# A change to a kernel

A Trainium2 kernel in raw Bass. Each change is traced through the code before it is run; then its result is given, and at the end why.

## The inputs

From the reference program:

~~~python
D_MODEL = 1024
BATCH = 1
SEQ = 512
DEPTH = 1
CHUNK = 64
Q_BLOCK = 128
CONV_DIM = D_MODEL // 2
CONV_WIDTH = 3
N_HEADS = 8
NOPE_DIM = 64
ROPE_DIM = 32
V_DIM = 64
Q_LORA = 384
KV_LORA = 256
ROPE_THETA = 10000.0
D_FF = 2816
PLE_DIM = 256
EPS = 1e-6
QK_DIM = NOPE_DIM + ROPE_DIM
SPLIT_SIZES = (CONV_DIM, CONV_DIM, CONV_DIM, Q_LORA, KV_LORA, ROPE_DIM, D_MODEL, D_MODEL)
N_IN = CONV_DIM * 3 + Q_LORA + KV_LORA + ROPE_DIM + 2 * D_MODEL
DEPTH_2 = 2
N_A_LAYERS = DEPTH_2 // 2
N_B_LAYERS = DEPTH_2 - N_A_LAYERS
MEM_LEN = 256
MEM_HEADS = 4
MEM_HEAD_DIM = 64
MEM_W = MEM_HEADS * MEM_HEAD_DIM
MIX_W = D_MODEL
MAIN_W = MIX_W - MEM_W
GLA_HEADS = 4
GLA_DV = MAIN_W // GLA_HEADS
GLA_DK = GLA_DV // 2
GLA_RANK = 16
GLA_GATE_NORM = 16.0
GLA_CHUNK = 16
NSA_HEADS = 12
NSA_GROUPS = 4
NSA_HEAD_DIM = MAIN_W // NSA_HEADS
NSA_REP = NSA_HEADS // NSA_GROUPS
CMP_BLOCK = 32
CMP_STRIDE = 16
CMP_HIDDEN = 128
SEL_BLOCK = 64
SEL_TOPK = 16
WINDOW = 512
Q_BLOCK_2 = 64
def setup_inputs(seed=0):
    out = dict(first_inputs(seed))
    for name, value in second_inputs(seed + 1).items():
        if name != "x":
            out[name + "_2"] = value
    return out
def setup_inputs(seed=0):
    import zlib
    import numpy as np
    out = dict(_drawn_inputs(seed))
    spreads = {}
    factors = {'g_q_lat': 8.0,
     'g_kv_lat': 7.558,
     'b_ffn_conv': 7.341,
     'mem_2': 2.972,
     'norm_mix_2': 8.0,
     'norm_mem_2': 8.0,
     'w_mem_kv_2': 2.954,
     'norm_ffn_2': 8.0,
     'conv_b_2': 8.0,
     'gla_w_gate_up_2': 4.158,
     'gla_b_gate_2': 37.217,
     'gla_out_norm_2': 8.0,
     'kv_norm_2': 24.841,
     'cmp_pos_2': 32.265,
     'cmp_b1_2': 176.815,
     'cmp_b2_2': 200.0,
     'rel_bias_2': 12.988,
     'final_norm_2': 22.89}
    for name, (base, spread) in spreads.items():
        noise = np.random.default_rng([zlib.crc32(name.encode()), seed]).standard_normal(out[name].shape)
        drawn = base * np.exp(spread * noise) if base else spread * noise
        out[name] = jnp.asarray(drawn.astype(out[name].dtype))
    for name, factor in factors.items():
        out[name] = (out[name] * factor).astype(out[name].dtype)
    return out
~~~

## The kernel

This version passes the check below. Parts that the changes do not touch are left out, as marked.

~~~python
from contextlib import ExitStack
import numpy as np
import concourse.bass as bass
from concourse import mybir
P = 128
S = 512
TT = S // P
D = 1024
KD = D // P
EPS = 1e-6
NEG = -1e30
CONV = 512
KC_ = CONV // P
# ... lines 14 to 18 left out
F_DIM = 2816
KF_ = F_DIM // P
# ... lines 21 to 31 left out
RING = 4
RAW = 2
UNIT = 1024
# ... lines 35 to 40 left out
WIDE = 3
# ... lines 42 to 53 left out
    units, at = [], UNIT
# ... lines 55 to 61 left out
def _cols(w, first, n=P):
    out = []
    for k in range(-(-w.shape[0] // P)):
        b = np.zeros((P, P), np.float32)
        rows = w[k * P:(k + 1) * P, first:first + n]
# ... lines 67 to 71 left out
def weight_units(a):
    u = []
    def tiles(w, firsts, n=P):
        u.extend(_pack([b for f in firsts for b in _cols(w, f, n)]))
    def spread(cols_, order=range(KD)):
        u.extend(_pack([c[k] for k in order for c in cols_[:WIDE]] + sum(cols_[WIDE:], [])))
# ... lines 78 to 93 left out
    at = 3 * CONV
# ... lines 95 to 152 left out
    at, where = 0, {}
# ... lines 154 to 170 left out
        at = COL[name] + shift
# ... lines 172 to 194 left out
        at = COL[f"pos{i}"]
        out[:, at:at + LP] = a["cmp_pos_2"][i].reshape(LP, P).T
        at = COL[f"w2_{i}"]
# ... lines 198 to 213 left out
def rows(a):
# ... lines 215 to 240 left out
    sums, masks = [(t > i) | (i == P - 1)], [np.eye(P)]
# ... lines 242 to 272 left out
    def did(self, ins, sem, wait=True):
# ... lines 274 to 280 left out
    def at(self, sem):
        n = self.n.get(sem, 0)
        if self.loop is None:
            return n
        i, start, per = self.loop
        return i * per[sem] + n if sem in per else n
# ... lines 287 to 289 left out
        _, start, per = self.loop
        for sem, n in self.n.items():
# ... lines 292 to 295 left out
def build_program(nc, weights, x_t, p_t, mem_t, cols, rws, positions, rel, wgate, consts, chunk, buckets,
# ... lines 297 to 304 left out
    whi = fix("whi", [P, RING, UNIT], F32R)
    wlo = fix("wlo", [P, RING, UNIT], F32R)
    h = fix("h", [P, KD, S])
    x_at = base[0]
    xhi = fix("xhi", [P, KD, S], F32R)
    xlo = fix("xlo", [P, KD, S], F32R)
    col = fix("col", [P, N_COL])
    row = fix("row", [P, N_ROW])
# ... lines 313 to 332 left out
    def put(name, shape, at, dt=F32):
# ... lines 334 to 337 left out
    fhi = put("fhi", [P, KF_, S], 0, F32R)
    flo = put("flo", [P, KF_, S], 44 * KB, F32R)
# ... lines 340 to 361 left out
    y_d = nc.alloc_sbuf_tensor_at("y_d", [P, KD, S], F32, offset=x_at + 16 * KB)
# ... lines 363 to 412 left out
    acc = ctx.enter_context(nc.psum_tensor("acc", [P, 4, S], F32))
# ... lines 414 to 437 left out
    sem = {n: ctx.enter_context(nc.semaphore(n)) for n in names}
    loaded = [ctx.enter_context(nc.semaphore(f"w_loaded{j}")) for j in range(RING)]
    in_x = [ctx.enter_context(nc.semaphore(f"in_x{j}")) for j in range(4)]
    mark = {}
# ... lines 442 to 477 left out
    class Plan:
# ... lines 479 to 503 left out
        def bank(self, item):
            return (item + self.shift) % 4
# ... lines 506 to 517 left out
        before, (a0, a1) = c["latest"], place(c, k)
# ... lines 519 to 523 left out
        before, x = c["held"], c["items"][e][j]
# ... lines 525 to 533 left out
    def _(sp):
# ... lines 535 to 544 left out
        for j in range(RAW, RING):
            sp.wait_ge(sem["w_split"], j - RAW + 1)
            load(j, j)
        with sp.Fori(1, N_UNITS // RING) as i:
            for j in range(RING):
                sp.wait_ge(sem["w_split"], i * RING + (j - RAW + 1))
                load(i * RING + j, j)
        for unit in range(N_UNITS // RING * RING, N_UNITS):
            sp.wait_ge(sem["w_split"], unit - RAW + 1)
# ... lines 554 to 559 left out
    def _(pool):
        def split(unit, j, turn, used):
            pool.wait_ge(loaded[j], turn)
            if used is not None:
                pool.wait_ge(sem["w_used"], used)
            pool.sem_inc(sem["w_open"], 1)
            nc.gpsimd.tensor_scalar(whi[:, j, :], wraw[:, j % RAW, :], 1.0, 1.0, ALU.mult, ALU.mult).then_inc(sem["w_hi"], 1)
            pool.wait_ge(sem["w_hi"], unit + 1)
            nc.gpsimd.tensor_tensor(wlo[:, j, :], wraw[:, j % RAW, :], plain(whi[:, j, :]),
                                    ALU.subtract).then_inc(sem["w_split"], 1)
        def split_part(j, part, hi, lo, at):
            nc.gpsimd.tensor_scalar(whi[:, j, part], wraw[:, j, part], 1.0, 1.0, ALU.mult, ALU.mult).then_inc(sem[hi], 1)
# ... lines 572 to 598 left out
        def add_squares(made, first, last):
            for k in range(first, last):
# ... lines 601 to 604 left out
                else:
                    pool.wait_ge(sem["ss_added"], made + k)
                    ins = nc.gpsimd.tensor_tensor(sqsum[:, :], sqsum[:, :], of, ALU.add)
                ins.then_inc(sem["ss_added"], 1)
        def normalise(plan, s):
            for c, j in [(c, j) for c in plan.couples for j in range(TT)]:
                pool.wait_ge(sem["r_ready"], (c["item"] + 2 * j) // 2 + 1)
                for e in range(2):
                    x = c["items"][e][j]
                    p_ = s[:, 2 * c["slot"] + e, x["off"]:x["off"] + x["n"]]
                    r = stat[:, c["slot"], 2, 2 * j + e:2 * j + e + 1]
# ... lines 616 to 623 left out
        splits(RAW, U_LATENT + RING - 1)
        normalise(plan_a, s_a)
        splits(U_LATENT + RING - 1, U_UP0 + WIDE)
        add_squares(SQ_UP0, 0, KD // 2)
        splits(U_UP0 + WIDE, U_UP0 + WIDE + 1)
        add_squares(SQ_UP0, KD // 2, KD)
        splits(U_UP0 + WIDE + 1, U_GLA + WIDE)
        add_squares(SQ_GLA, 0, KD // 2)
        splits(U_GLA + WIDE, U_GLA + WIDE + 1)
        add_squares(SQ_GLA, KD // 2, KD)
        splits(U_GLA + WIDE + 1, U_MEMORY + RING - 1)
# ... lines 635 to 639 left out
        for pair in range(2):
# ... lines 641 to 643 left out
            nc.gpsimd.tensor_tensor(xlo[:, 6 + pair, :], mo[:, pair, :], plain(xhi[:, 6 + pair, :]), ALU.subtract)\
                .then_inc(sem["mo_ready"], 1)
        splits(U_MEMORY + RING - 1, U_BRANCH - 2)
# ... lines 647 to 659 left out
    def _(pe):
        t = 0
        un = 0
        xs = 0
# ... lines 664 to 666 left out
        def bank(tile, n=S, p=P):
            return acc[0:p, tile % 4, 0:n]
# ... lines 669 to 672 left out
        def again(count):
            pe.wait_ge(sem["acc_free"], t - 2)
            for _ in range(count):
                nc.tensor.matmul(bank(t - 3), fhi[:, 0, 0:P], fhi[:, 1, :], start=True, stop=True)
        def open_tile(tile, turn=None):
            if turn is not None:
                pe.wait_ge(sem["acc_free"], turn)
            elif tile >= 4:
                pe.wait_ge(sem["acc_free"], tile - 3)
        def three(o, a_hi, a_lo, b_hi, b_lo, start, stop, begins=False, done=None):
            m = nc.tensor.matmul(o, a_hi, b_hi, start=start, stop=False)
            if begins:
                m.then_inc(sem["w_used"], 1)
            nc.tensor.matmul(o, a_lo, b_hi, start=False, stop=False)
            m = nc.tensor.matmul(o, a_hi, b_lo, start=False, stop=stop)
            if done is not None:
                m.then_inc(done, 1)
        def spread(x_hi, x_lo, arrivals=None, between=None, order=range(KD), begun=(), apart=0, early=None):
            nonlocal t, un
            if arrivals is None:
                arrivals = {k: xs + k + 1 for k in range(KD)}
            for turn, k in enumerate(order):
                if between and k in between:
                    between[k]()
                if k in arrivals:
                    pe.wait_ge(sem["x_ready"], arrivals[k])
                for m in range(WIDE):
                    if (turn, m) in begun:
                        continue
                    if turn == 0 and m >= apart:
                        open_tile(t + m - apart)
                    piece = turn * WIDE + m
                    if early and piece in early:
                        pe.wait_ge(sem["w_first"], early[piece])
                    elif piece % 8 == 0 or (early and piece in (2 * WIDE, 12)):
                        pe.wait_ge(sem["w_split"], un + 1)
                    slot, c = un % RING, piece % 8 * P
                    three(sc[:, m, :] if m < apart else bank(t + m - apart), whi[:, slot, c:c + P], wlo[:, slot, c:c + P], x_hi[:, k, :],
                          x_lo[:, k, :], turn == 0, turn == KD - 1, piece % 8 == 0 and un > 0,
# ... lines 712 to 717 stand in the diff
            for m in range(tiles):
                open_tile(t)
                for k in range(kts):
                    if piece % 8 == 0:
                        pe.wait_ge(sem["w_split"], un + 1)
                    if m == 0 and k < fresh and (late is None or k == 0 or k > late):
                        pe.wait_ge(sem["x_ready"], xs + (k if late is None else max(k, late)) + 1)
                    if between and (m, k) in between:
                        between[m, k]()
                    slot, c = un % RING, piece % 8 * P
                    three(bank(t, n), whi[:, slot, c:c + P], wlo[:, slot, c:c + P], x_hi[:, k, 0:n],
                          x_lo[:, k, 0:n], k == 0, k == kts - 1, piece % 8 == 0 and un > 0,
                          sem["acc_ready"] if k == kts - 1 else
                          sem["x_free"] if release and m == tiles - 1 else None)
                    piece += 1
                    if piece % 8 == 0 or (m == tiles - 1 and k == kts - 1):
# ... lines 734 to 736 left out
        def hidden(j):
            nonlocal t
            open_tile(t)
            for k in range(LP):
                m = nc.tensor.matmul(bank(t, NG * NCMP), w1[:, 2 * j + k // 8, k % 8 * P:(k % 8 + 1) * P], zw[j][:, k, :],
                                     start=k == 0, stop=k == LP - 1)
            m.then_inc(sem["acc_ready"], 1)
            t += 1
        def led(x_hi, x_lo, kts, tiles):
            nonlocal t, un
            order = [(m, k) for k in range(kts) for m in range(WIDE)] + [(m, k) for m in range(WIDE, tiles) for k in range(kts)]
            for piece, (m, k) in enumerate(order):
                if k == 0:
                    open_tile(t + m)
                if m == 0:
                    pe.wait_ge(sem["x_ready"], xs + k + 1)
                if piece % 8 == 0:
                    pe.wait_ge(sem["w_split"], un + 1)
                slot, c = un % RING, piece % 8 * P
                three(bank(t + m), whi[:, slot, c:c + P], wlo[:, slot, c:c + P], x_hi[:, k, :], x_lo[:, k, :],
                      k == 0, k == kts - 1, piece % 8 == 0, sem["acc_ready"] if k == kts - 1 else None)
                un += piece % 8 == 7
            t += tiles
        def stationary_loop(x_hi, x_lo, turns, groups=4, kts=KD, fresh=None):
            nonlocal t, un
            per = -(-kts // 8)
            assert groups % 4 == 0
            with pe.Fori(0, turns) as i:
                for m in range(groups):
                    open_tile(t + m, i * groups + (t + m - 3))
                    for k in range(kts):
                        unit = m * per + k // 8
                        if k % 8 == 0:
                            pe.wait_ge(sem["w_split"], i * (groups * per) + (un + unit + 1))
                        if fresh and m == 0 and k in fresh:
                            pe.wait_ge(sem["x_ready"], fresh[k])
                        slot, c = (un + unit) % RING, k % 8 * P
                        three(bank(t + m), whi[:, slot, c:c + P], wlo[:, slot, c:c + P], x_hi[:, k, :],
                              x_lo[:, k, :], k == 0, k == kts - 1, k % 8 == 0,
                              sem["acc_ready"] if k == kts - 1 else None)
            t += turns * groups
            un += turns * groups * per
        def moving(x_hi, x_lo, kts, n, tiles=TT, release=False):
            nonlocal t, un
            per = UNIT // n
            for k in range(kts):
                if k % per == 0:
                    pe.wait_ge(sem["w_split"], un + 1)
                slot, c = un % RING, k % per * n
                for i in range(tiles):
                    if k == 0:
                        open_tile(t + i)
                    a = slice(i * P, (i + 1) * P)
                    three(bank(t + i, n), x_hi[:, k, a], x_lo[:, k, a], whi[:, slot, c:c + n],
                          wlo[:, slot, c:c + n], k == 0, k == kts - 1, k % per == 0 and i == 0,
                          sem["acc_ready"] if k == kts - 1 else
                          sem["x_free"] if release and i == tiles - 1 else None)
                if k % per == per - 1 or k == kts - 1:
                    un += 1
            t += tiles
        def narrow(o, w, width, done):
            strips = P // width
            for k in range(KD):
                g = k % strips
                m = nc.tensor.matmul(o[g * width:(g + 1) * width, :], w[:, k, :], h[:, k, :], start=k < strips,
                                     stop=k >= KD - strips, skip_group_check=True)
            m.then_inc(done, 1)
        def half_moving(half):
            nonlocal t, un
            for i in range(2):
                open_tile(t + i)
            for k in range(KD):
                if k % 4 == 0:
                    pe.wait_ge(sem["w_split"], un + k // 4 + 1)
                slot, c = (un + k // 4) % RING, k % 4 * 256
                for i in range(2):
                    a = slice((2 * half + i) * P, (2 * half + i + 1) * P)
                    three(bank(t + i, 256), xhi[:, k, a], xlo[:, k, a], whi[:, slot, c:c + 256],
                          wlo[:, slot, c:c + 256], k == 0, k == KD - 1, half and k % 4 == 0 and i == 0,
                          sem["acc_ready"] if k == KD - 1 else None)
            un += 2 * half
            t += 2
        def sum_features(n, tiles=TT, last=None, meanwhile=None):
            nonlocal bc, ss
# ... lines 821 to 828 left out
            for i in range(tiles):
                m = nc.tensor.matmul(pv[:, i:i + 1], sqsum[:, i * P:(i + 1) * P], ones[:, 0:1],
                                     start=last is None or i == 0, stop=last is None, skip_group_check=True)
            if meanwhile is not None:
                meanwhile()
            if last is not None:
                pe.wait_ge(sem["sq_ready"], N_SQUARES)
                for i in range(tiles):
                    m = nc.tensor.matmul(pv[:, i:i + 1], last[:, i * P:(i + 1) * P], ones[:, 0:1],
                                         start=False, stop=True, skip_group_check=True)
            m.then_inc(sem["bc_ready"], 1)
            bc += 1
        def spread_roots(of, tiles=TT, o=pv, done="rs_ready"):
# ... lines 842 to 845 left out
        def memory(layer, sums, roots):
            nonlocal t, un, xs
            _, m_hi, m_lo = mem[layer]
            mark["mem", layer] = t
            for k in range(KD):
                pe.wait_ge(sem["x_ready"], xs + k + 1)
                if k % 2 == 0:
                    pe.wait_ge(sem["w_split"], un + 1)
                if k == sums:
                    sum_features(KD)
                if k == roots:
                    spread_roots(root_t)
                slot, c = un % RING, k % 2 * (UNIT // 2)
                first, last = k == 0, k == KD - 1
                done = sem["acc_ready"] if last else None
                for i in range(2):
                    if first:
                        open_tile(t + i)
                    w = slice(c + i * P, c + (i + 1) * P)
                    three(bank(t + i, MEM), whi[:, slot, w], wlo[:, slot, w], m_hi[:, k, :], m_lo[:, k, :],
                          first, last, k % 2 == 0 and i == 0, done)
                w = slice(c + 2 * P, c + UNIT // 2)
                for i in range(2):
                    if first:
                        open_tile(t + 2 + i)
                    a = slice(i * P, (i + 1) * P)
# ... lines 872 to 876 left out
        def compressed_scores(j):
# ... lines 878 to 886 left out
            m.then_inc(sem["acc_ready"], 1)
            t += 1
        def compressed_turn(j):
# ... lines 890 to 892 left out
            for i in range(TT):
                part = slice(i * P, (i + 1) * P)
                m = nc.tensor.transpose(sc[:, j % 2, part], s_c[:, j, part], ident)
            m.then_inc(sem["ct_ready"], 1)
        def query_part(k):
            nonlocal un
            if k == 0:
                pe.wait_ge(sem["w_split"], un + 1)
                pe.wait_ge(sem["rs_taken"], bc)
                pe.wait_ge(sem["o_free"], pairs_done)
            slot, w = un % RING, slice(k * P, (k + 1) * P)
            three(pv[:, :], whi[:, slot, w], wlo[:, slot, w], xhi[:, k, :], xlo[:, k, :], k == 0, k == KD - 1, k == 0,
                  sem["mq_ready"] if k == KD - 1 else None)
            un += k == KD - 1
        def branch_part(k):
            if k == 0:
                pe.wait_ge(sem["rs_taken"], bc)
            slot, c = (un - 1) % RING, (KC_ + k) * P
            three(pv[:, :], whi[:, slot, c:c + P], wlo[:, slot, c:c + P], yhi[:, k, :], ylo[:, k, :], k == 0, k == KC_ - 1,
                  done=sem["ya_ready"] if k == KC_ - 1 else None)
        def attention(plan, s, pts, between=None, meanwhile=None):
            nonlocal pairs_done
# ... lines 915 to 919 left out
            def scores(n, j):
                c, g = plan.couple(n), n * TT + j
                if between and g in between:
                    between[g]()
                for e in range(2):
                    item = c["item"] + 2 * j + e
                    if item - plan.first["item"] < 4:
                        pe.wait_ge(sem["acc_free"], opened - (opened - 1 - plan.bank(item)) % 4)
                    else:
                        pe.wait_ge(sem["s_ready"], item - 3)
                for e in range(2):
                    x = c["items"][e][j]
                    nc.tensor.matmul(acc[:, plan.bank(c["item"] + 2 * j + e), 0:x["n"]], x["q"][0], x["k"], start=True,
# ... lines 933 to 935 left out
            def turn(c, k):
                for e in range(2):
# ... lines 938 to 946 left out
                    for b, a in enumerate(blocks):
                        m = nc.tensor.transpose(sc[:, e, b * P:(b + 1) * P], s[:, 2 * c["slot"] + e, a:a + P], ident)
                    m.then_inc(sem["t_ready"], 1)
            def values(c, k):
                nonlocal pairs_done
                last = k == len(c["turns"][0]) - 1
# ... lines 953 to 958 left out
                if last and c["compressed"] is not None:
                    pair = c["compressed"]
                    pe.wait_ge(sem["pc_ready"], pair // 2 + 1)
                    nc.tensor.matmul(o, vcw[:, pair, :], pt_c[pair // 2], start=False, stop=False, skip_group_check=True)
                for part in range(len(c["turns"][0][k])):
                    size = P * len(c["turns"][0][k][part]["src"])
                    for e in range(2):
                        m = nc.tensor.matmul(o[e * 64:e * 64 + 64, S - size:S], c["turns"][e][k][part]["v"],
                                             pts[:, e, c0:c0 + size], start=c["opens"] and k == 0,
                                             stop=c["closes"] and last, skip_group_check=True)
                    c0 += size
                m.then_inc(sem["pv_done"], 1)
                pairs_done += last and c["closes"]
# ... lines 972 to 981 left out
                    turn(b, 1)
                    if not c:
                        values(b, 0)
                if c:
                    scores(n, 2)
                    scores(n, 3)
                if third(b):
                    turn(b, 2)
                if c and third(a):
                    values(a, 2)
                if c and b:
                    values(b, 0)
                if b:
                    values(b, 1)
            pe.wait_ge(sem["s_ready"], plan.n["item"])
            pe.wait_ge(sem["act_copied"], plan.n["act"])
            pe.wait_ge(sem["dve_copied"], plan.n["dve"])
# ... lines 999 to 1005 stand in the diff
            up = t
            stationary_loop(fhi, flo, KD // 4, kts=KF_,
                            fresh={k: xs + max(k, KF_ - 4) + 1 for k in (0, *range(KF_ - 3, KF_))})
            xs += KF_
            return up
        idle(N_IDLE[0])
        pe.wait_ge(sem["hi_ready"], 1)
        idle(N_IDLE[1])
        pe.wait_ge(sem["w_first"], 1)
        idle(N_IDLE[2])
        spread(xhi, xlo, early={0: 2, WIDE: 4, 8: 6})
        pe.wait_ge(sem["in_const"], 16)
        xs += KD
        stationary(xhi, xlo, KD, 1, between={(0, 2): lambda: sum_features(KD), (0, 4): lambda: spread_roots(root_t)})
        stationary_loop(xhi, xlo, 2)
        pe.wait_ge(sem["in_rel"], 16)
        pe.wait_ge(sem["in_bk"], 16)
        for n0, n1 in ((0, S), (S, TW)):
            open_tile(t)
            nc.tensor.matmul(bank(t, n1 - n0, NH), relv[0:BUCKETS + 1, 0:NH], bk[0:BUCKETS + 1, n0:n1],
                             start=True, stop=True).then_inc(sem["acc_ready"], 1)
            t += 1
        stationary_loop(xhi, xlo, 2)
        stationary(xhi, xlo, KD, 2, between={(0, 2): lambda: sum_features(3), (0, 6): lambda: spread_roots(root_t),
                                             (1, 2): lambda: sum_features(2), (1, 6): lambda: spread_roots(root_t)})
        stationary_loop(xhi, xlo, 3)
        xs += KC_
        mark["q"] = t
        stationary(lathi[:, 0:3, :], latlo[:, 0:3, :], 3, HA * QK // P, fresh=3)
        xs += 3
        pe.wait_ge(sem["x_ready"], xs + 2)
        xs += 2
        moving(lathi[:, 3:5, :], latlo[:, 3:5, :], 2, HA * VD)
        mark["k"] = t
        stationary(lathi[:, 3:5, :], latlo[:, 3:5, :], 2, 4)
        stationary(yhi, ylo, KC_, KD - 1)
        pe.wait_ge(sem["qkv_ready"], 2)
        pe.wait_ge(sem["rot_placed"], 16 * 2 * HA)
        assert un == U_LATENT
        attention(plan_a, s_a, pt_a, {LAG * TT: lambda: pe.wait_ge(sem["ya_taken"], 1)},
                  {g: lambda g=g: branch_part(g) for g in range(KC_)})
        mark["mix"] = t
        led(yhi, ylo, KC_, KD)
        xs += HA // 2
        stationary(xhi, xlo, KD, KD, fresh=KD, between={(3, 0): lambda: sum_features(KD, MEM // P),
                                                        (3, 3): lambda: spread_roots(rstd_mt, MEM // P)})
        xs += KD
        memory(0, 2, 3)
        mark["up0"] = feed_forward(False)
        mark["down0"] = t
        pe.wait_ge(sem["x_ready"], xs + 2)
        xs += 2
        stationary(p_hi, p_lo, 2, KD, between={(3, 0): lambda: sum_features(KD), (4, 0): lambda: spread_roots(root_t)})
        mark["ple"] = t
        spread(xhi, xlo)
        xs += KD
        stationary(xhi, xlo, KD, 5)
        memory(1, 3, 5)
        spread(xhi, xlo)
        xs += KD
        def low_rank():
            pe.wait_ge(sem["wn_ready"], 1)
            narrow(sc[:, 0, :], wn, QUAD, sem["lr_raw"])
            spread_roots(rstd_t)
        stationary(xhi, xlo, KD, 1, between={(0, 2): lambda: sum_features(KD), (0, 4): low_rank})
        stationary(xhi, xlo, KD, 2)
        pe.wait_ge(sem["lr_ready"], 1)
        pe.wait_ge(sem["in_wg"], 16 * (P // QUAD))
        for i in range(TT):
            open_tile(t)
            nc.tensor.matmul(bank(t, GH * GDK), lr[:, i * P:(i + 1) * P], wg[:, :],
                             start=True, stop=True).then_inc(sem["acc_ready"], 1)
            t += 1
        stationary(xhi, xlo, KD, 2)
        for hd in range(GH):
            open_tile(t)
            for i in range(TT):
                w = slice(i * P, (i + 1) * P)
                m = nc.tensor.matmul(acc[:, t % 4, w], kg[0:GDK, hd, w], qg[0:GDK, hd, w], start=True, stop=True)
            m.then_inc(sem["acc_ready"], 1)
            t += 1
        def memory_scores(pair, half):
            nonlocal t
            for e in range(2):
                open_tile(t + e)
            for i in range(2):
                for e in range(2):
                    p = slice(e * MDH, (e + 1) * MDH)
# ... lines 1094 to 1096 left out
                    if i:
                        m.then_inc(sem["acc_ready"], 1)
# ... lines 1099 to 1109 left out
        def memory_values(pair):
            nonlocal t
            open_tile(t)
            for b in range(2):
                for e in range(2):
                    pe.wait_ge(sem["mc_ready"], 4 * pair + 2 * b + e + 1)
                for e in range(2):
                    hd = 2 * pair + e
                    m = nc.tensor.matmul(acc[e * MDH:(e + 1) * MDH, t % 4, :], mv[0][:, b, hd * MDH:(hd + 1) * MDH],
                                         pt_m[:, e, b, :], start=b == 0, stop=b == 1, skip_group_check=True)
            m.then_inc(sem["acc_ready"], 1)
            t += 1
            mark["memory", pair] = t
        def filler():
            nonlocal halves
            half_moving(halves % 2)
            halves += 1
            mark["filled", halves] = t
        def decays(turn):
            nonlocal e_done
# ... lines 1130 to 1132 left out
            for b in range(2):
                for i in range(TT // 2 if part < 4 else TT):
# ... lines 1135 to 1141 left out
                    a = slice(hd * GDK, (hd + 1) * GDK)
# ... lines 1143 to 1146 left out
        def products(turn):
            nonlocal t
            part, hd = G_ROUNDS[turn]
            for j in range(2 if part < 4 else 0):
                lv, fb = 2 * part + j, f[0:GDK, hd, j, :]
                open_tile(t)
# ... lines 1153 to 1164 left out
                m.then_inc(sem["acc_ready"], 1)
                t += 1
                mark["placed", hd] = t
        def additions(hd):
            nonlocal t
            pe.wait_ge(sem["kout_ready"], hd + 1)
            pe.wait_ge(sem["acc_free"], mark["filled", 6])
            for tiles in ((0, 1), (2,)):
# ... lines 1173 to 1177 left out
                m.then_inc(sem["acc_ready"], 1)
# ... lines 1179 to 1195 left out
        for turn in range(len(G_ROUNDS)):
# ... lines 1197 to 1204 left out
        def gla_out(i):
# ... lines 1206 to 1213 left out
            for hd in range(GH):
                vcols = slice(hd * GDV, (hd + 1) * GDV)
                if i == 0:
                    pe.wait_ge(sem["acc_free"], mark["placed", hd])
# ... lines 1218 to 1224 left out
        def og_turn(i):
            nonlocal t
            pe.wait_ge(sem["og_ready"], i + 1)
            for first, last in ((0, 4), (4, 6)):
# ... lines 1229 to 1232 left out
                m.then_inc(sem["acc_ready"], 1)
                t += 1
        def memory_pieces():
            pe.wait_ge(sem["w_split"], un + 1)
# ... lines 1237 to 1253 left out
        stationary(xhi, xlo, KD, 5, release=True)
# ... lines 1255 to 1258 left out
        stationary(xhi, xlo, KD, 5, between={(0, 0): lambda: sum_features(KD),
                                             (0, 2): lambda: spread_roots(rstd_t)})
# ... lines 1261 to 1271 left out
        narrow(bank(t), wn2, P // 2, sem["acc_ready"])
# ... lines 1273 to 1275 left out
        nc.tensor.matmul(bank(t, NG * NCMP, NDH), C("w2_0", 0, NDH), hid[:, 0, 0:NG * NCMP], start=True,
                         stop=True).then_inc(sem["acc_ready"], 1)
# ... lines 1278 to 1283 left out
        m.then_inc(sem["acc_ready"], 1)
# ... lines 1285 to 1291 left out
        m.then_inc(sem["acc_ready"], 1)
# ... lines 1293 to 1309 left out
        stationary(xhi, xlo, KD, 5, release=True)
        mark["free", "nffn2"] = t
        feed_forward(True)
        sum_features(KD - 1, last=sq[:, 0, :], meanwhile=lambda: again(N_AGAIN[0]))
# ... lines 1314 to 1318 left out
    def _(dve):
# ... lines 1320 to 1325 left out
        V = nc.vector
        def take(p=P, cols_=S):
            i = t if n.loop is None else n.loop[0] * n.loop[2][sem["acc_free"]] + t
            dve.wait_ge(sem["acc_ready"], i + 1)
            return acc[0:p, t % 4, 0:cols_]
        def give(ins):
            nonlocal t
            n.did(ins, sem["acc_free"])
            t += 1
        def did(ins):
            n.did(ins, sem["dve_step"])
        def split(hi, lo, src, gain=None):
            if gain is None:
                did(V.tensor_copy(hi, src))
                n.did(V.tensor_tensor(lo, src, plain(hi), ALU.subtract), sem["x_ready"])
            else:
                did(V.tensor_scalar(hi, src, gain, None, ALU.mult))
                n.did(V.scalar_tensor_tensor(lo, src, gain, plain(hi), ALU.mult, ALU.subtract),
                      sem["x_ready"])
        def add_square(first, cols_=S, of=None):
            nonlocal sqs
# ... lines 1347 to 1350 left out
            else:
                dve.wait_ge(sem["ss_added"], sqs)
                ins = V.tensor_tensor(sqsum[:, 0:cols_], sqsum[:, 0:cols_], s, ALU.add)
            n.did(ins, sem["ss_added"], False)
            sqs += 1
        def invert(of=root_t):
            nonlocal rs
# ... lines 1358 to 1363 left out
        def roots(to):
            invert()
            factor(to[:, :])
        def stage(gain, before):
            for k in range(KD):
                before(k)
                split(xhi[:, k, :], xlo[:, k, :], h[:, k, :], C(gain, k))
                add_square(k == 0, of=sqbanks)
        def lows(gain, first, last):
            if first == 0:
                mark["x", gain] = n.at(sem["x_ready"])
            for k in range(first, last):
                dve.wait_ge(sem["hi_ready"], his + k + 1)
                n.did(V.tensor_tensor(xlo[:, k, :], ebank[k % 2], plain(xhi[:, k, :]), ALU.subtract), sem["x_ready"])
        def entry(gain, apart=0):
            nonlocal his
            for k in range(KD - 1):
                if k < apart:
                    dve.wait_ge(sem["apart_ready"], k + 1)
                    n.did(V.tensor_tensor(h[:, k, :], h[:, k, :], sc[:, k, :], ALU.add), sem["src_ready"])
# ... lines 1384 to 1392 left out
        def stage_after(y, post, gain, squares=True, meanwhile=None, inverted=False):
            nonlocal his, sqs
# ... lines 1395 to 1397 left out
            for k in range(KD + 1):
                if k < KD:
# ... lines 1400 to 1403 left out
                    n.did(V.tensor_tensor(to, to, h[:, k, :], ALU.add), sem["src_ready"], False)
                    if k == KD - 1:
                        n.tell(sem["rs_taken"])
                if k:
                    dve.wait_ge(sem["hi_ready"], his + k)
                    high, low, of = plain(xhi[:, k - 1, :]), xlo[:, k - 1, :], ebank[(k - 1) % 2]
                    if gain is None:
                        ins = V.tensor_tensor(low, of, high, ALU.subtract)
                    else:
                        ins = V.scalar_tensor_tensor(low, of, C(gain, k - 1), high, ALU.mult, ALU.subtract)
                    n.did(ins, sem["x_ready"])
                if meanwhile and k in meanwhile:
                    meanwhile[k]()
            if squares:
                sqs += KD
            his += KD
        def residual(k):
            ins = V.tensor_tensor(h[:, k, :], h[:, k, :], take(), ALU.add)
            give(ins)
            n.tell(sem["src_ready"])
        def gather_down(y):
            for k in range(KD):
                give(V.tensor_copy(y[:, k, :], take()))
                n.tell(sem["src_ready"])
                add_square(k == 0, of=sqbanks)
        def feed_forward(which):
            roots(rstd)
            did(V.memset(u[:, :, 0:2], 0.0))
            per = {sem["acc_free"]: 4, sem["u_ready"]: 4, sem["dve_step"]: 4, sem["c_ready"]: 4,
                   sem["fm_ready"]: 2, sem["x_ready"]: 2}
            c0 = COL[which]
            a0 = ffn_seen[0]
            with dve.Fori(0, KF_ // 2) as i:
                n.enter(i, per)
                def low(pair):
                    hi, lo = (to[:, bass.ds(i * 2 + pair, 1), :].rearrange("p a n -> p (a n)") for to in (fhi, flo))
                    dve.wait_ge(sem["fh_ready"], i * 2 + (a0 * 2 + pair + 1))
                    n.did(V.tensor_tensor(lo, fprod, plain(hi), ALU.subtract), sem["x_ready"])
                for pair in range(2):
                    for half in range(2):
                        src = take()
                        give(V.tensor_tensor(u[:, half, 2:], src, rstd[:, :], ALU.mult))
                        n.tell(sem["u_ready"])
                    if pair:
                        low(0)
                    for half in range(2):
                        j = 2 * pair + half
                        w = [col[:, bass.ds(i * 16 + (c0 + 8 * pair + 4 * half + tap), 1)] for tap in range(2)]
                        dve.wait_ge(sem["a_ready"], i * 4 + (a0 * 4 + j + 1))
                        c = conv[half]
                        did(V.scalar_tensor_tensor(c, u[:, half, 1:S + 1], w[1], c, ALU.mult, ALU.add))
                        n.did(V.scalar_tensor_tensor(c, u[:, half, 0:S], w[0], c, ALU.mult, ALU.add),
                              sem["c_ready"])
                    dve.wait_ge(sem["v_ready"], i * 2 + (a0 * 2 + pair + 1))
                    n.did(V.tensor_tensor(fprod, sq[:, 0, :], conv[1], ALU.mult), sem["fm_ready"])
                low(1)
            n.leave(KF_ // 2)
            t_add(4 * (KF_ // 2 - 1))
            ffn_seen[0] += KF_ // 2
        ffn_seen = [0]
        def t_add(k):
            nonlocal t
            t += k
        def softmaxes(plan, s, pts, between=None):
            def scored(at, j):
                if between and at * TT + j in between:
                    between[at * TT + j]()
                c = plan.couple(at)
                for e in range(2):
# ... lines 1473 to 1476 left out
                    n.did(V.tensor_tensor_reduce(s[:, 2 * c["slot"] + e, x["off"]:x["off"] + x["n"]],
                                                 acc[:, plan.bank(item), 0:x["n"]], x["bias"], 1.0, 3e38, ALU.add, ALU.min,
                                                 stat[:, c["slot"], 0, 2 * j + e:2 * j + e + 1]), sem["s_ready"], False)
            def inverted(c, j):
                dve.wait_ge(sem["p_ready"], c["item"] + 2 * j + 2)
                n.did(V.reciprocal(stat[:, c["slot"], 2, 2 * j:2 * j + 2], stat[:, c["slot"], 1, 2 * j:2 * j + 2]),
# ... lines 1483 to 1489 left out
            def output(c):
# ... lines 1491 to 1496 left out
                n.did(V.tensor_tensor(lo[:, tile, :], of, plain(hi[:, tile, :]), ALU.subtract),
                      sem["x_ready"])
# ... lines 1499 to 1522 left out
        def memory_low(layer, k):
            if k == 0:
                mark["memory x", layer] = n.at(sem["x_ready"])
            dve.wait_ge(sem["mm_ready"], KD * layer + k + 1)
            n.did(V.tensor_tensor(mem[layer][2][:, k, :], ebank[k % 2][:, 0:MEM], plain(mem[layer][1][:, k, :]),
                                  ALU.subtract), sem["x_ready"])
        def memory_out(layer):
# ... lines 1530 to 1532 left out
            for i in range(2):
                n.tell(sem["acc_free"])
# ... lines 1535 to 1539 left out
        add_square(False, of=ebank[2:])
# ... lines 1541 to 1565 left out
        def conv_low(i):
            dve.wait_ge(sem["yh_ready"], i + 1)
            n.did(V.tensor_tensor(ylo[:, i, :], conv[i % 2], plain(yhi[:, i, :]), ALU.subtract), sem["x_ready"])
        for i in range(KC_):
# ... lines 1570 to 1577 left out
            did(V.scalar_tensor_tensor(c, prod[:, 1:S + 1], C("conv_a", 3 * i + 1), c, ALU.mult, ALU.add))
            did(V.scalar_tensor_tensor(c, prod[:, 0:S], C("conv_a", 3 * i), c, ALU.mult, ALU.add))
# ... lines 1580 to 1605 left out
        roots(rstd2)
# ... lines 1607 to 1618 left out
        rot, swapped = slice(NOPE, QK), slice(QK, P)
        did(V.tensor_copy(tmp[rot, :], kpe[swapped, :]))
        did(V.tensor_tensor(kpe[rot, :], kpe[rot, :], tmp[rot, :], ALU.add))
# ... lines 1622 to 1628 left out
        n.did(V.tensor_tensor(sq[:, 0, :], sq[:, 0, :], tmp[:, :], ALU.add), sem["rot_ready"], False)
        n.did(V.tensor_tensor(sq[:, 1, :], sq[:, 1, :], rstd2[:, :], ALU.subtract), sem["rot_ready"], False)
        for i in range(HA // 2):
            dve.wait_ge(sem["q_copied"], i + 1)
            n.tell(sem["acc_free"])
# ... lines 1634 to 1636 left out
        for i in range(0, 4, 2):
# ... lines 1638 to 1641 left out
            n.tell(sem["acc_free"])
# ... lines 1643 to 1654 left out
        def mixed_low(i):
            dve.wait_ge(sem["mh_ready"], i + 1)
            give(V.tensor_tensor(xlo[:, i, :], acc[:, (t0 + i) % 4, :], plain(xhi[:, i, :]), ALU.subtract))
            n.tell(sem["x_ready"])
        for i in range(KD):
            a = acc[:, (t0 + i) % 4, :]
            dve.wait_ge(sem["acc_ready"], t0 + i + 1)
            dve.wait_ge(sem["sig_ready"], KD + i + 1)
            did(V.tensor_tensor(a, a, sg[:, KD + i, :], ALU.mult))
            n.did(V.tensor_tensor(a, a, sg[:, i, :], ALU.add), sem["mix_ready"])
            if i:
                mixed_low(i - 1)
        mixed_low(KD - 1)
        dve.wait_ge(sem["dist_out"], 16)
        for k in range(KD):
            memory_low(0, k)
            add_square(k == 0, MEM, of=ebank[2:])
        invert(rstd_mt)
        factor(rstd_m[:, :])
        gather_down(y_o)
        stage_after(y_o, "mix_post", "ffn_pre", meanwhile={1: lambda: memory_out(0)})
        feed_forward("ffn0")
        dve.wait_ge(sem["in_p"], 16)
        for k in range(2):
            split(p_hi[:, k, :], p_lo[:, k, :], p_f[:, k, :])
        gather_down(y_d)
        invert()
        def embedded(first, last):
            for k in range(first, last):
                dve.wait_ge(sem["e_copied"], k + 1)
                n.tell(sem["acc_free"])
        embedded(0, 4)
        stage_after(y_d, "ffn_post", None, squares=False, inverted=True,
                    meanwhile={1: lambda: embedded(4, 6), 2: lambda: embedded(6, 7), 3: lambda: embedded(7, KD)})
        t_add(KD)
        for k in range(KD):
            dve.wait_ge(sem["ple_sig"], k + 1)
            give(V.tensor_tensor(e[:, k, :], e[:, k, :], take(), ALU.mult))
            n.tell(sem["src_ready"])
            memory_low(1, k)
            if k:
                add_square(k == 1, of=sqbanks)
        add_square(False, of=sqbanks)
# ... lines 1698 to 1705 left out
        def queries(i):
            a, own, third = take(), slice(0, GDK), slice(i * QUAD, (i + 1) * QUAD)
# ... lines 1708 to 1711 left out
        def keys(i):
            a, own, third = take(), slice(0, GDK), slice(i * QUAD, (i + 1) * QUAD)
# ... lines 1714 to 1722 left out
        for i in range(TT):
            give(V.tensor_tensor(la[:, i, :], take(P, GH * GDK), row[:, 0:GH * GDK], ALU.add))
# ... lines 1725 to 1734 left out
        def take_half():
            nonlocal halves
# ... lines 1737 to 1749 left out
        def memory_lowest(pair, half):
            for e in range(2):
                a = take()
                for j in range(2):
                    i = 2 * half + j
                    ins = V.tensor_tensor_reduce(s_m[pair][:, e, i, :], a[:, j * MEM:(j + 1) * MEM], zeros, 1.0,
                                                 3e38, ALU.add, ALU.min, stat[:, pair, 0, TT * e + i:TT * e + i + 1])
# ... lines 1757 to 1833 left out
        for turn in range(len(G_ROUNDS)):
# ... lines 1835 to 1854 left out
        def og_out(i):
            nonlocal his
            for first, last in ((0, 4), (4, 6)):
# ... lines 1858 to 1863 left out
                n.tell(sem["x_ready"])
# ... lines 1865 to 1896 left out
        for part in range(2):
# ... lines 1898 to 1902 left out
        for part in range(2):
# ... lines 1904 to 1906 left out
        n.n[sem["acc_free"]] += TT
# ... lines 1908 to 2003 left out
    def _(act):
# ... lines 2005 to 2024 left out
        def ahead(gain, first, last, released=True):
            nonlocal freed
            for k in range(first, last):
# ... lines 2028 to 2030 left out
                elif released:
                    act.wait_ge(sem["acc_ready"], mark["free", gain])
                if k >= 2:
                    act.wait_ge(sem["x_ready"], mark["x", gain] + k - 1)
# ... lines 2035 to 2053 left out
        def memory_ahead(layer, k):
            raw, gain = mem[layer][0][:, k, :], C(f"nmem{layer}", k)
            act.wait_ge(sem[f"in_mem{layer}"], 16)
            act.wait_ge(sem["x_ready"], mark["memory x", layer] + max(0, k - 1))
            n.did(A.activation(ebank[k % 2][:, 0:MEM], raw, ACT.Identity, scale=gain), sem["act_step"], False)
            n.did(A.activation(mem[layer][1][:, k, :], raw, ACT.Identity, scale=gain), sem["mm_ready"], False)
        def memory_values(layer):
            for i in range(2):
                tile = mark["mem", layer] + 2 + i
                act.wait_ge(sem["acc_ready"], tile + 1)
                n.did(A.activation(mv[layer][:, i, :], acc[:, tile % 4, 0:MH * MDH], ACT.Identity, scale=rstd_mt[:, i:i + 1]),
                      sem["mv_ready"], False)
        def squares(tiles, to=None):
# ... lines 2067 to 2076 left out
        def feed_forward(which, func):
            nonlocal fed
            c0 = COL[which]
            warm(func)
            per = {sem["a_ready"]: 4, sem["v_ready"]: 2, sem["fh_ready"]: 2}
            with act.Fori(0, KF_ // 2) as i:
                n.enter(i, per)
                for pair in range(2):
                    for half in range(2):
                        j = 2 * pair + half
                        w2, b = (col[:, bass.ds(i * 16 + (c0 + 8 * pair + 4 * half + x), 1)] for x in (2, 3))
                        act.wait_ge(sem["u_ready"], i * 4 + (4 * fed + j + 1))
                        n.did(A.activation(conv[half], u[:, half, 2:], ACT.Identity, scale=w2, bias=b),
                              sem["a_ready"])
                    act.wait_ge(sem["c_ready"], i * 4 + (4 * fed + 2 * pair + 1))
                    n.did(A.activation(sq[:, 0, :], conv[0], func), sem["v_ready"])
                    act.wait_ge(sem["fm_ready"], i * 2 + (2 * fed + pair + 1))
                    n.did(A.activation(fhi[:, bass.ds(i * 2 + pair, 1), :].rearrange("p a n -> p (a n)"), fprod,
                                       ACT.Copy), sem["fh_ready"])
            n.leave(KF_ // 2)
            fed += KF_ // 2
        def softmaxes(plan, s, pts, between=None):
# ... lines 2099 to 2134 left out
        def tiles(x, count=KD):
# ... lines 2136 to 2180 left out
        def pair(to, tile, first, scale):
            act.wait_ge(sem["acc_ready"], tile + 1)
# ... lines 2183 to 2197 left out
        def write_distances():
            act.wait_ge(sem["vr_ready"], 1)
            act.wait_ge(sem["w_split"], U_LATENT + RING - 1)
# ... lines 2201 to 2205 left out
        for i in range(KD):
            act.wait_ge(sem["mix_ready"], i + 1)
            n.did(A.activation(xhi[:, i, :], acc[:, (mark["mix"] + i) % 4, :], ACT.Copy), sem["mh_ready"])
# ... lines 2209 to 2220 left out
        act.wait_ge(sem["acc_ready"], mark["up0"])
# ... lines 2222 to 2224 left out
        act.wait_ge(sem["acc_ready"], mark["down0"])
        load(mem[1][0][:, :, :], mem_t, "in_mem1")
        def embedded(first, last):
            for k in range(first, last):
                tile = mark["down0"] + k
                act.wait_ge(sem["acc_ready"], tile + 1)
# ... lines 2231 to 2243 left out
        for k in range(KD + 1):
            if k < KD:
                tile = mark["ple"] + k
                act.wait_ge(sem["acc_ready"], tile + 1)
# ... lines 2248 to 2280 left out
        def memory_copied(pair):
            for b in range(2):
                for e in range(2):
                    act.wait_ge(sem["mt_ready"], 4 * pair + 2 * b + e + 1)
                    if pair:
                        act.wait_ge(sem["acc_ready"], mark["memory", pair - 1])
# ... lines 2287 to 2296 left out
        for turn in range(len(G_ROUNDS)):
# ... lines 2298 to 2312 left out
        for i in range(TT):
            if i + 1 < TT:
                og_squares(i + 1)
            for first, last in ((0, 4), (4, 6)):
                tile = mark["og"] + 2 * i + first // 4
                act.wait_ge(sem["acc_ready"], tile + 1)
# ... lines 2319 to 2346 left out
        for i in range(TT):
            tile = mark["vs"] + i
            act.wait_ge(sem["acc_ready"], tile + 1)
            for j in range(2):
# ... lines 2351 to 2354 left out
                else:
                    n.did(ins, sem["acc_free"], False)
# ... lines 2357 to 2403 left out
    sums, masks = decay_tables()
# ... lines 2405 to 2428 left out
~~~

## The check

Each version is built for the chip and then run in the instruction-level simulator with its race detector on. The run must end, and the outputs must be finite and agree with the reference within bounds. A version can fail by a data race, a semaphore race, a deadlock, NaN or inf, wrong values, a read of memory that it has not written, or a refusal by the build. The simulator fills memory that was never written with NaN and refuses most reads of bytes that still belong to an earlier tile.

## Change 1, to the kernel above

~~~diff
--- before.py
+++ after.py
@@ -712,6 +712,40 @@
                           (sem["apart_ready"] if m < apart else sem["acc_ready"]) if turn == KD - 1 else None)
                     un += piece % 8 == 7
             t += WIDE - apart
+        def spread_by_rows(x_hi, x_lo, between=None):
+            nonlocal t, un
+            upper, lower = slice(0, P // 2), slice(P // 2, P)
+            due = None
+            def product(rows, k, turn, m, signal):
+                slot, c = (un + (k * WIDE + m) // 8) % RING, (k * WIDE + m) % 8 * P
+                w, x = ((whi, x_hi), (wlo, x_hi), (whi, x_lo))[turn]
+                p = nc.tensor.matmul(bank(t + m), w[rows, slot, c:c + P], x[rows, k, :], start=k == turn == 0 and rows is upper,
+                                     stop=k == KD - 1 and turn == 2 and rows is lower, skip_group_check=True)
+                if signal is not None:
+                    p.then_inc(signal, 1)
+            for k in range(KD):
+                if between and k in between:
+                    if due is not None:
+                        product(lower, *due)
+                        due = None
+                    between[k]()
+                pe.wait_ge(sem["x_ready"], xs + k + 1)
+                crosses = any((k * WIDE + m) % 8 == 0 for m in range(WIDE)) and k
+                for turn in range(3):
+                    for m in range(WIDE):
+                        if turn == 0 and k == 0:
+                            open_tile(t + m)
+                        if turn == 0 and (k * WIDE + m) % 8 == 0:
+                            pe.wait_ge(sem["w_split"], un + (k * WIDE + m) // 8 + 1)
+                        product(upper, k, turn, m, sem["w_used"] if k == turn == m == 0 else None)
+                        if due is not None:
+                            product(lower, *due)
+                        last = turn == 2 and m == WIDE - 1
+                        due = k, turn, m, (sem["acc_ready"] if k == KD - 1 and turn == 2 else
+                                           sem["w_used"] if crosses and last else None)
+            product(lower, *due)
+            t += WIDE
+            un += KD * WIDE // 8
         def stationary(x_hi, x_lo, kts, tiles, n=S, fresh=0, late=None, between=None, release=False):
             nonlocal t, un
             piece = 0
@@ -999,7 +1033,7 @@
         def feed_forward(squared):
             nonlocal xs
             squares, roots = lambda: sum_features(KD), lambda: spread_roots(root_t)
-            spread(xhi, xlo, between={4: squares, 7: roots} if squared else None)
+            spread_by_rows(xhi, xlo, {4: squares, 7: roots} if squared else None)
             xs += KD
             stationary(xhi, xlo, KD, 1, between=None if squared else {(0, 2): squares, (0, 4): roots})
             stationary_loop(xhi, xlo, (U_FFN_UP - 4) // 4)
~~~

### Trace

1. The diff, in order.
 - Hunk 1 adds `spread_by_rows(x_hi, x_lo, between)` in the PE program. It touches PSUM `acc` banks `(t+m)%4` for m = 0..2, SBUF `whi`, `wlo`, `xhi`, `xlo` by partition halves 0-63 and 64-127, the semaphores `x_ready`, `w_split`, `acc_free` (through `open_tile`), `w_used`, `acc_ready`, and the counters `t`, `un`.
 - Hunk 2 replaces the `spread(...)` call in `feed_forward` with `spread_by_rows(xhi, xlo, {4: squares, 7: roots} if squared else None)`. It runs three times, once through `feed_forward(False)` and twice through `feed_forward(True)`.

2. Schedule by hand. Each k has nine products (turn 0..2, m 0..2). For the first: `product(upper, 0, 0, 0, w_used)`, due = (0,0,0,None). Next: upper(0,0,1), then lower(0,0,0); upper(0,0,2), lower(0,0,1); upper(0,1,0), lower(0,0,2). Thus a lower half always trails by one, and adjacent matmuls are upper of piece n+1 and lower of piece n. These two address different `m`, so different banks: upper (m=1) in bank t+1, lower (m=0) in bank t. Next comes upper (m=2) after lower (m=0), then lower (m=1) after upper (m=2).

3. Question: can two row tiles write one bank at once? The Trainium skill's PSUM page says different row tiles may not access the same PSUM bank at the same time, and that software must keep them apart. The sequence of banks is U0 U1 L0 U2 L1 U0 L2 U1 L0 U2 L1 ... Adjacent pairs: U0/U1 are the same row tile. U1/L0 differ in bank, as do L0/U2, U2/L1, L1/U0, U0/L2 and L2/U1. At distance two: U0→L0 (U0, U1, L0) shares bank 0 across row tiles with one matmul between; later, U2 L1 U0 L2 U1 L0 puts U1 and L1 at distance three. In general U(n) is followed by L(n-1), U(n+1), L(n): distance three in steady state. L(n) is followed by U(n+2), L(n+1), U(n+3), also distance three in the same bank.

4. Does distance three keep them apart? With row tiling the U stream runs on rows 0-63 and L on rows 64-127; each stream is serial within its own rows. U(n) and U(n+1) use the same rows, so U(n+1) streams after U(n). L(n) follows U(n+1) in program order, and the TensorE page states that MATMULs are pc-monotone in start and in end. L(n) starts no earlier than U(n+1), which starts after U(n) has streamed its 512 columns. Thus L(n) and U(n) are separated by one streaming time. Conversely U(n+3) follows L(n+1), and L(n+1) waits for L(n) in its rows. So in hardware terms the design is deliberate: bank sharing never overlaps.

5. First two products: U0 U1 L0. L0 starts after U1 starts, which is after U0 streams. That closes in the same manner. At `between[k]()`: for k = 4 the lower `due` is flushed first, so the sequence is ... U(n), L(n-1), L(n), with U(n) and L(n) in the same bank m=2. Here n = (k=3, turn 2, m=2). Preceding it: U(n), L(n-1), then L(n). L(n-1) is emitted after U(n), in rows 64-127, and runs concurrently with U(n). L(n) follows L(n-1) serially. L(n-1) starts at or after U(n)'s start, and L(n) starts after L(n-1) has streamed, so it starts after U(n) has streamed. The flush is therefore apart as well. The same holds at k = 7 and at the final `product(lower, *due)`.

6. After the flush, `between[4]()` issues `sum_features(KD)`, full-row matmuls into `pv`; then U(k=4, m=0). The previous write to bank 0 was L(k=3, turn 2, m=0), well before. Then U0 at k=4 sets due with no lower, and U1, L0 as at the start. This holds.

7. Accumulation flags. `start=k == turn == 0 and rows is upper`: the chained comparison is k==turn and turn==0, so only the k=0, turn 0 upper matmul of each bank clears. L0 at k=0 has start False and adds, since U0 set the bits of its 512 output columns on all partitions (M = 128, N = 512). U0 precedes L0 in issue order and TensorE PSUM writes land in issue order. The stop flag falls on the lower, k=7, turn 2. Sum: over both halves, `whi*x_hi + wlo*x_hi + whi*x_lo`, the same three products as `three`. Values hold.

8. Operands. `w[rows, slot, c:c+P]` on partitions 64-127 and `x[rows, k, :]` on the same partitions: K = 64, start 0 or 64, and output partition 0. The row tile follows from where the operands start, here 0 or 64. Dtype is F32R for all four. N = 512, one bank. The existing kernel has K=64 matmuls at partition e*64 for memory scores.

9. Weight slots. Pieces are k*3+m, 24 in all, three units. Crossings: piece 8 is k=2, m=2; piece 16 is k=5, m=1; piece 0 is k=0. `w_split` waits: k=0 m=0 waits un+1; k=2 m=2 waits un+2; k=5 m=1 waits un+3. Each occurs at turn 0, before the U product reading that unit. Turn 1 and 2 at k=2 reread unit 0 for m=0,1 (pieces 6,7) and unit 1 for m=2. All waited.

10. `w_used` semantics. In `three`, `begins` on the first matmul of unit u says that all matmuls of unit u-1 have finished, and one increment is given per unit begun. In the new code, `k == turn == m == 0` increments on the upper first product: the previous user of unit un-1 is entirely earlier, so ordered completion suffices. At k=2, the increment sits on the lower (2, 2, 2), the last product of k=2. Unit 0's last reads are pieces 6,7 at turn 2: L(2,2,1) precedes L(2,2,2). At k=5: unit 1 last read is piece 15 (k=5, m=0), L(5,2,0) earlier. Three increments per call, as `spread` gives (piece 0, 8, 16 with un > 0).

11. Is delaying the increment a deadlock? pool split for unit v into slot v%4 waits `w_used`. PE at k=2 waits `w_split` ≥ un+2 before the increment that releases unit 0. Unit un+1 needs slot (un+1)%4, freed by unit un-3, whose release is the increment at the start of unit un-2. Already given. At k=5 it waits un+3, unit un+2, whose slot was held by un-2, released at un-1's start. Fine. The raw copy wait uses `w_split`, not `w_used`. Pool also does `add_squares(SQ_UP0, ...)` between splits: `splits(U_LATENT+RING-1, U_UP0+WIDE)`, then squares 0..4, one more split U_UP0+3, and squares 4..8.

12. Does that order cycle? Unit U_UP0+3 uses the slot of U_UP0-1, released by the increment at the first matmul of U_UP0. Given at the k=0 product. Unit U_UP0+2 needs U_UP0-2. Those first three splits are done before squares, and PE waits for `x_ready` only by k. The squares of layer 0 feed `sum_features` in the following `stationary`, beyond this function. For layer 1, `{4: squares, 7: roots}` waits: `sum_features(KD)` at k=4 relies on sums unaffected by this loop's weights in the unchanged `spread`; both calls sit before k's `x_ready` wait, as before. No new wait is added.

13. `acc_ready`: signalled on lower with k=7 and turn 2, for m=0,1,2 in order, one per tile. `due`'s signal at k=7: crosses is false (pieces 21,22,23), so no conflict. `acc_ready` comes in tile order. `open_tile(t+m)` is at k=0, turn 0 before each upper first write; tiles t..t+2, wait acc_free ≥ tile-3. Correct.

14. `x_ready` for k: `xs + k + 1` waited before any read of k; lower of k-1 issued after this wait, harmless. The flush before `between` at k = 4 puts the lower product ahead of the sum. xhi reuse: later writers wait on `acc_ready` of following tiles, which come after. `un += 24//8 = 3`, `t += 3` match `spread`.

15. Remaining concern: whether the simulator's PSUM conflict check treats two row tiles writing one bank with no semaphore between as a race. The Tile rule about row tiles warns of the same thing, and steps 4-5 rest on ordered starts. The kernel's own `values` uses column tiles in one bank and `memory_scores` uses row halves whose bank choice is `t+e`, with the loop `for i, for e` alternating e, so each bank there has one row tile. So the passing code gives no precedent of two row tiles in one bank printed here. The hardware's sums are kept apart by a full stream, and TensorE order on PSUM is program order.

16. Weighing. Counts, flags, slots and operands close. The riskiest access is the lower-row write into the bank its upper half has just written; the trailing `due` order together with the flush before `between` closes it. The forecast is a pass, with the row-tile bank conflict as the leading alternative.

Verdict before the run: it passes the check (chance of passing: 69 in 100).

### Result

The version failed with a data race.

~~~text
PsumBankConflict: PSUM bank conflict (core 0): PE WRITE(acc) and the earlier PE WRITE(acc) both use PSUM bank 1, partitions 0-31, and nothing orders them: the earlier instruction is PE instruction #1597 and engine PE is only synchronized with PE instructions through #1590. PSUM collision: two Tensor Engine matmuls from different row tiles (stationary operands at SBUF partitions 0 and 64, tiling mode 64x128) write the same PSUM bank quadrant (partitions 0-127 and 0-127) without ordering. The PE array runs different row tiles of one tiling mode concurrently; on trn2 this is NRT error 1004 (PSUM_COLLISION) at 4 or more fp32 columns per matmul and silently wrong sums at 1-2 columns.
Prior Instruction I-2536 :  PE Matmult wait:S[w_split]>=60 out=[dt.float32@acc_set+512:[[2048, 128], [1, 512]]] in=[dt.float32r@xhi_53_set:[[4096, 64], [1, 512]], dt.float32r@whi_50_set+3072:[[4096, 64], [1, 128]]] start_tensor_calc=True stop_tensor_calc=False tile_size=(64, 128) tile_position=(0, 0)  update:S[w_used]++1
Current Instruction I-2539 :  PE Matmult out=[dt.float32@acc_set+512:[[2048, 128], [1, 512]]] in=[dt.float32r@xhi_53_set+262144:[[4096, 64], [1, 512]], dt.float32r@whi_50_set+265216:[[4096, 64], [1, 128]]] start_tensor_calc=False stop_tensor_calc=False tile_size=(64, 128) tile_position=(64, 0) 
~~~

## Trying a fix

In the message, #1597 (I-2536, SBUF partition 0, `w_used`) is the upper product of k, turn, m = 0. I-2539 is its lower half at partition 64. Both write bank 1, and PE knows its own completions only through #1590. `spread_by_rows` issues U0, U1, L0 with no wait on U0. Distance in the queue, even with monotone starts and ends, is not a synchronisation. The reverse pair, a lower product followed by the next upper product in its bank, is equally unguarded in all 72 steps. A repair can wait before each product for the previous product of that bank, without serialising the other bank's half. A completion count inside `product` covers steady state, starts and flushes; products already carrying `w_used` are covered by the next product's increment.

~~~diff
--- before.py
+++ after.py
@@ -439,4 +439,5 @@
     loaded = [ctx.enter_context(nc.semaphore(f"w_loaded{j}")) for j in range(RING)]
     in_x = [ctx.enter_context(nc.semaphore(f"in_x{j}")) for j in range(4)]
+    row_tiles = ctx.enter_context(nc.semaphore("row_tiles"))
     mark = {}
     zeros = rstd_m[:, :]
@@ -713,14 +714,22 @@
                     un += piece % 8 == 7
             t += WIDE - apart
+        tiled = [0]
         def spread_by_rows(x_hi, x_lo, between=None):
             nonlocal t, un
             upper, lower = slice(0, P // 2), slice(P // 2, P)
             due = None
+            latest = {}
             def product(rows, k, turn, m, signal):
+                if m in latest:
+                    pe.wait_ge(row_tiles, latest[m])
                 slot, c = (un + (k * WIDE + m) // 8) % RING, (k * WIDE + m) % 8 * P
                 w, x = ((whi, x_hi), (wlo, x_hi), (whi, x_lo))[turn]
                 p = nc.tensor.matmul(bank(t + m), w[rows, slot, c:c + P], x[rows, k, :], start=k == turn == 0 and rows is upper,
                                      stop=k == KD - 1 and turn == 2 and rows is lower, skip_group_check=True)
-                if signal is not None:
+                latest[m] = tiled[0] + 1
+                if signal is None:
+                    p.then_inc(row_tiles, 1)
+                    tiled[0] += 1
+                else:
                     p.then_inc(signal, 1)
             for k in range(KD):
~~~

Every same-bank change of row tile now follows a wait on a completed increment. No wait can starve: after each `w_used` product, another counted product is issued before its bank is used again. Products carrying `acc_ready` have no later user here. The count continues across all three calls. Remaining risks are the extra semaphore, the detector's treatment of PE waiting on itself, and a fault hidden behind the first conflict. Chance of passing: 82 in 100.

The patched version passed the check.

The run confirms that waits tied to each bank's previous product satisfy the check; the patched version was not run on a chip. The patch cures the fault and keeps the row split. It gives up the first U1/L0 overlap, since L0 waits for U1's increment. The reverse pair is not unguarded "in all 72 steps": the last three lower products have no successor in a call, leaving 69.

## Why change 1 failed

The Trainium skill's PSUM page decides it: row tiles may not write one bank at the same time, and software must synchronize them. Before, `spread` used full-row operands, one row tile, so queue order sufficed. Chip harm is unclear: the skill measures a collision for concurrent writes, but whether one matmul's lag keeps these apart is not run. The message calls row tiles concurrent; the TensorE page adds ordered starts and ends.

The trace in hindsight. Step 4 went wrong, at "So in hardware terms the design is deliberate: bank sharing never overlaps." It turned ordered starts and ends, plus an assumed full stream between the halves, into bank exclusion. The TensorE page says a back-to-back matmul overlaps the previous one's drain and that row tiles start about 4 ns apart. Ordered starts and ends therefore do not show that one row tile's PSUM writes finish before another's begin.

Step 3 had already quoted the rule that software must synchronize, and the printed sequence has no wait that depends on U0's completion. That was enough to forecast a data race. Step 5 repeats the same argument, first for the opening and then for the flush before `between[k]()`, where only L(n-1), which it calls concurrent with U(n), separates U(n) from L(n). Step 6's "This holds." is false for the same reason: after the flush it accepts the opening order again.

Step 15 named the exact checker objection and found no precedent in the printed code, yet it repeated step 4's error in "kept apart by a full stream", and step 16 closed the objection with the trailing `due` order. Step 7's "TensorE PSUM writes land in issue order" cannot replace synchronization across row tiles. The patched version keeps the trailing order and adds the missing waits on completion.

To carry over. When a change splits a matmul's contraction into row tiles (here, operands starting at partitions 0 and 64), check that different row tiles do not write the same PSUM bank and 32-partition quadrant, which a bank for each row tile ensures, or that a wait or an explicit drain proves the other tile's write complete. Issue order and a spacing of a few matmuls do not supply that proof.
